# A change to a kernel

A Trainium2 kernel in raw Bass. Each change is traced through the code before it is run; then its result is given, and at the end why.

## The inputs

From the reference program:

~~~python
D_MODEL = 2048
BATCH = 1
SEQ = 256
DEPTH = 2
MEM_TOKENS = 256
EPS = 1e-6
ROPE_THETA = 10000.0
Q_BLOCK = 128
MLA_HEADS = D_MODEL // 256
QK_NOPE_DIM = 128
QK_ROPE_DIM = 64
QK_HEAD_DIM = QK_NOPE_DIM + QK_ROPE_DIM
V_HEAD_DIM = 128
Q_LORA_RANK = D_MODEL // 4
KV_LORA_RANK = D_MODEL // 8
MLA_WIDTH = MLA_HEADS * V_HEAD_DIM
CONV_WIDTH = D_MODEL // 4
CONV_K = 3
MEM_HEADS = 4
MEM_HEAD_DIM = D_MODEL // 16
MEM_WIDTH = MEM_HEADS * MEM_HEAD_DIM
MIX_WIDTH = MLA_WIDTH + CONV_WIDTH + MEM_WIDTH
IN_SPLITS = (Q_LORA_RANK, KV_LORA_RANK, QK_ROPE_DIM, CONV_WIDTH, CONV_WIDTH, CONV_WIDTH, MEM_WIDTH, MIX_WIDTH)
IN_COLS = Q_LORA_RANK + KV_LORA_RANK + QK_ROPE_DIM + 3 * CONV_WIDTH + MEM_WIDTH + MIX_WIDTH
DEPTH_2 = 1
GRID_W = 64
CTX_LEN = 256
N_MIXERS = 3
N_MOD = 6
MLP_HIDDEN = 4 * D_MODEL
NORM_EPS = 1e-6
FNET_GROUPS = 8
FNET_GROUP_DIM = D_MODEL // FNET_GROUPS
HGRN_EXPAND = 128
HGRN_HEADS = D_MODEL // HGRN_EXPAND
HGRN_DK = HGRN_EXPAND
HGRN_CHUNK = 16
def setup_inputs(seed=0):
    out = dict(first_inputs(seed))
    for name, value in second_inputs(seed + 1).items():
        if name != "x":
            out[name + "_2"] = value
    return out
def setup_inputs(seed=0):
    import zlib
    import numpy as np
    out = dict(_drawn_inputs(seed))
    spreads = {}
    factors = {'q_norm_g': 8.0, 'kv_norm_g': 8.0, 'mem_norm_g': 8.0, 'b_mod_2': 6.4, 'norm_g_2': 4.31}
    for name, (base, spread) in spreads.items():
        noise = np.random.default_rng([zlib.crc32(name.encode()), seed]).standard_normal(out[name].shape)
        drawn = base * np.exp(spread * noise) if base else spread * noise
        out[name] = __import__('jax').numpy.asarray(drawn.astype(out[name].dtype))
    for name, factor in factors.items():
        out[name] = (out[name] * factor).astype(out[name].dtype)
    return out
~~~

## The kernel

This version passes the check below. Parts that the changes do not touch are left out, as marked.

~~~python
from contextlib import ExitStack
import concourse.bass as bass
from concourse import mybir
F32 = mybir.dt.float32
F32R = mybir.dt.float32r
I32 = mybir.dt.int32
BF16 = mybir.dt.bfloat16
ALU = mybir.AluOpType
ACT = mybir.ActivationFunctionType
AX_X = mybir.AxisListType.X
P = 128
D = 2048
SEQ = 256
MT = SEQ // P
KT = D // P
DEPTH = 2
HEADS, NOPE, ROPE, VD = 8, 128, 64, 128
QHEAD = NOPE + ROPE
# ... lines 19 to 23 left out
EPS = 1e-6
# ... lines 25 to 45 left out
NG = len(GROUPS)
# ... lines 47 to 49 left out
H_AT = [2 * u for u in UNIT_AT]
# ... lines 51 to 56 left out
FN_H = DEPTH * LH
ML_H = FN_H + 32
END_H = ML_H + 4 * 64
# ... lines 60 to 70 left out
ACT0, DVE0 = act_reads(DEPTH - 1, NG - 1), dve_reads(DEPTH - 1, NG - 1)
DVE1 = DVE0 + 4
BY_TOKEN = (FN_H - 8, ML_H - 8, END_H - 8)
# ... lines 74 to 105 left out
def mod_slots():
# ... lines 107 to 115 left out
    for q in range(2):
        for s in range(64):
            if s % 8 in (2, 3, 5, 6) and (q or s > 8):
                yield ML_H + 64 * q + s
def may_sum(step):
    if step < FN_H:
        s = step % LH
        return 18 <= s < LH - 1 and s not in M3_BUSY and s - 1 not in M3_BUSY and step < BY_TOKEN[0] - 1
    if step < ML_H:
        return step < BY_TOKEN[1] - 1
    return 37 <= (step - ML_H) % 64 <= 44
MOD_LAST = [p[2] for p in MOD_PASS[1:]] + [MOD_UNITS]
GAP_PASS = 2
def pass_of(j):
    return max(c for c, p in enumerate(MOD_PASS) if p[2] <= j)
def mod_plan():
    units, sums, free = {}, {}, -1
    for step in mod_slots():
# ... lines 134 to 136 left out
        if len(units) == MOD_LAST[GAP_PASS]:
            free = ML_H + 8
# ... lines 139 to 143 left out
    return units, sums
MOD_AT, MOD_SUM = mod_plan()
assert len(MOD_AT) == MOD_UNITS and len(MOD_SUM) == len(MOD_PASS) - 1
MOD_END = {c: step for step, c in MOD_SUM.items()}
CV_AT = (4, 5, 9, 10)
# ... lines 149 to 155 stand in the diff
BY_DVE = (slice(768, 1408), slice(1408, D))
PI = 3.1415925
INV_TURN = 0.15915494309189535
ROUNDER = 12582912.0
TURN_PARTS = (6.28125, 0.001934051513671875, 1.255422830581665e-06, 2.430840251310684e-10)
def fourier_tiles(g):
    first = 8 * (g // 4) + g % 4
    return slice(first, first + 5, 4)
# ... lines 164 to 168 left out
def build_program(nc, x, memt, positions, small, w_in, w_uq, w_ukv, w_mk, w_mv, w_o, post_g,
# ... lines 170 to 172 left out
    with ctx:
        origin = nc.sbuf_base + (-nc.sbuf_base) % 64
        def at(name, shape, kb, dt=F32):
            return nc.alloc_sbuf_tensor_at(name, shape, dt, offset=origin + int(kb * 1024))
        def sem(name):
            return ctx.enter_context(nc.semaphore(name))
# ... lines 179 to 184 left out
        X = at("X", [P, MT, D], 112)
        A = 128
# ... lines 187 to 194 left out
        junk = at("junk", [P, D], A, BF16)
# ... lines 196 to 198 left out
        xn = at("xn", [P, MT, D], A + 12)
        csx = at("csx", [P, MT, SEQ], A + 36)
        otok = at("otok", [P, MT, D], A + 12)
# ... lines 202 to 225 left out
        post = at("post", [P, D], A + 44)
# ... lines 227 to 230 left out
        rowb = at("rowb", [P, D], A + 52)
# ... lines 232 to 236 left out
        fin = at("fin", [P, MT, D], A + 36)
        warm = at("warm", [P, SEQ], A + 54, F32R)
        modw = [at(f"modw{i}", [P, 1024], A + 61 + 4 * i) for i in range(MRING)]
        modacc = at("modacc", [P, 1024], A + 73)
        token_dft = at("token_dft", [P, MT, SEQ], A + 32)
# ... lines 242 to 247 stand in the diff
        sel = at("sel", [P, 8], m + 0.53125)
        gs = at("gs", [P, G_CONST], m + 0.5625)
        alike = at("alike", [P, 6 * P], A + 50)
        modT = at("modT", [P, NMOD * KT], m + 0.8125)
        ngs = at("ngs", [P, 4 * KT], m + 1.1875)
# ... lines 253 to 255 left out
        A2 = at("A2", [P, KT], m + 1.6875)
        cv = at("cv", [P, 3 * KT], m + 1.75)
        ropev = at("ropev", [P, 2], m + 1.9375)
        sc = at("sc", [P, 96], m + 1.96875)
        SS, MS, RS = 0, 4, 8
        LS, LM, LR = 12, 16, 20
        NM, RSUM, RINV = 24, 28, 32
# ... lines 263 to 268 stand in the diff
        flat_banks = banks.rearrange("p b n -> p (b n)")
        acc = [flat_banks[:, 1024 * i:1024 * (i + 1)] for i in range(2)]
        M = [banks[:, 4 + i, :] for i in range(4)]
        pair = [flat_banks[:, 1024 * i:1024 * (i + 1)] for i in range(4)]
        MODCOL = 480
        GAP_SUMS = banks[:, 1, 0:32]
        def bank(g):
            return banks[:, g, :]
        raw_in = [sem(f"raw_in{i}") for i in range(RAW)]
        tile_in = [sem(f"tile_in{i}") for i in range(3)]
        keys_copied, keys_scaled, values_scaled = map(sem, ("keys_copied", "keys_scaled", "values_scaled"))
        second_in = [sem(f"second_in{i}") for i in range(2)]
        third_in, second_hi, second_lo, warm_set = map(sem, ("third_in", "second_hi", "second_lo", "warm_set"))
        hi_ready, lo_ready, half_used = sem("hi_ready"), sem("lo_ready"), sem("half_used")
        acc_act, acc_dve = sem("acc_act"), sem("acc_dve")
        ident_in, small_in, post_in = map(sem, ("ident_in", "small_in", "post_in"))
        x_in = [sem(f"x_in{i}") for i in range(MT)]
        mem_in = [sem(f"mem_in{i}") for i in range(4)]
        memr_in = [sem(f"memr_in{i}") for i in range(2)]
        vec_in, rope_in, c_in, dft_in = map(sem, ("vec_in", "rope_in", "c_in", "dft_in"))
        ones_set, pow_set = sem("ones_set"), sem("pow_set")
        rope_step, ang_ready, sin_ready, c_exp, cv_step = map(sem, ("rope_step", "ang_ready", "sin_ready", "c_exp", "cv_step"))
        sq_step, pool_step = sem("sq_step"), sem("pool_step")
        mem_sq, mem_add, mem_sum, mem_ss, mem_rstd, mem_rot, mem_T, mem_row, mem_hi, mem_lo = map(sem, (
            "mem_sq", "mem_add", "mem_sum", "mem_ss", "mem_rstd", "mem_rot", "mem_T", "mem_row", "mem_hi", "mem_lo"))
        x_ss, x_rstd, x_xn, x_T, x_hi, x_lo = map(sem, ("x_ss", "x_rstd", "x_xn", "x_T", "x_hi", "x_lo"))
        LN = ("ss", "rstd", "norm", "T", "hi", "lo")
        lat = [{n: sem(f"{w}_{n}") for n in LN} for w in ("q", "kv")]
        rope_hi, rope_lo = sem("rope_hi"), sem("rope_lo")
        kpe_T, swap_in, rope_prod, rope_out, conv_step = map(sem, ("kpe_T", "swap_in", "rope_prod", "rope_out", "conv_step"))
        S_ready, mx_ready, nm_ready, exp_ready, inv_ready, P_ready, PT_done, PT_out, PV_done, o_out = map(sem, (
            "S_ready", "mx_ready", "nm_ready", "exp_ready", "inv_ready", "P_ready", "PT_done", "PT_out", "PV_done", "o_out"))
        g_tanh, y_val, y_hi, y_lo = map(sem, ("g_tanh", "y_val", "y_hi", "y_lo"))
        row_sq, o_ms, o_rstd, x_new, x_ms = map(sem, ("row_sq", "o_ms", "o_rstd", "x_new", "x_ms"))
        mod_in = [sem(f"mod_in{i}") for i in range(MRING)]
        mod_used, mod_T, mod_out = map(sem, ("mod_used", "mod_T", "mod_out"))
        r_ready, r_T, rows_ready, rows_out = map(sem, ("r_ready", "r_T", "rows_ready", "rows_out"))
        row_in = [sem(f"row_in{i}") for i in range(2)]
        token_done, row_out, x_part = map(sem, ("token_done", "row_out", "x_part"))
        csx_ready, ab_ps, ab_out, ab_val, ab_two, f_ps, f_pq, f_mix, f_hi, f_lo = map(sem, (
            "csx_ready", "ab_ps", "ab_out", "ab_val", "ab_two", "f_ps", "f_pq", "f_mix", "f_hi", "f_lo"))
        x2_xn, x2_T, x2_val, x2_hi, x2_lo = map(sem, ("x2_xn", "x2_T", "x2_val", "x2_hi", "x2_lo"))
        x_copied, x_sum, conv_in, conv_out = map(sem, ("x_copied", "x_sum", "conv_in", "conv_out"))
        sel_set, cv_T, cv_ready, a2_ready = map(sem, ("sel_set", "cv_T", "cv_ready", "a2_ready"))
        x2_T0, x2_T1, x2_hi0, x2_lo0 = map(sem, ("x2_T0", "x2_T1", "x2_hi0", "x2_lo0"))
        first_hi, first_lo = sem("first_hi"), sem("first_lo")
# ... lines 315 to 321 stand in the diff
            if u >= RAW:
                sp.wait_ge(half_used, 2 * (u - RAW) + 2)
            sp.dma_start(dst, src).then_inc(raw_in[u % RAW], 16)
        def loaded(step):
            u = step // 2
            return (third_in, 16) if step == 4 else (raw_in[u % RAW], 16 * (u // RAW + 1))
# ... lines 328 to 335 left out
        def hi_part(step, n):
            for i, s in enumerate(BY_TOKEN):
# ... lines 338 to 340 left out
        def split_hi(act, step):
# ... lines 342 to 344 left out
            if step >= HIR:
                act.wait_ge(half_used, free_after(step))
            nc.scalar.activation(hi_part(step, n), raw[u % RAW][:, (step % 2) * n:(step % 2) * n + n],
                                 ACT.Copy).then_inc(hi_ready, 1)
        def split_lo(dve, step):
            u, n = step // 2, half_of(step)
            dve.wait_ge(hi_ready, step + 1)
            part = slice((step % 2) * n, (step % 2) * n + n)
            nc.vector.tensor_tensor(wlo[u % RAW][:, part], raw[u % RAW][:, part],
                                    hi_part(step, n).bitcast(F32), ALU.subtract).then_inc(lo_ready, 1)
# ... lines 355 to 361 left out
        def fm_half(step, ps, act_in, cols, k0, nk, first, last, width, only=None):
# ... lines 363 to 372 left out
        def tm_half(step, ps, act_in, k0, nk, first, last, width, tokens=range(MT)):
# ... lines 374 to 386 left out
        def pair_of(o, hi, lo, k, narrow_first, first, last):
# ... lines 388 to 400 left out
        def pair_half(step, b0, k0, nk, first, last, only=None):
# ... lines 402 to 427 left out
        def mod(i):
            return modT[:, i * KT:(i + 1) * KT]
        def ng(i):
            return ngs[:, i * KT:(i + 1) * KT]
# ... lines 432 to 559 left out
        def _(act):
            def square(t, n):
                nc.scalar.activation(junk[:, :], X[:, t, :], ACT.Square, scale=D ** -0.5,
                                     accum_out=sc[:, SS + 2 + t:SS + 3 + t]).then_inc(sq_step, 1)
                act.wait_ge(sq_step, n)
            def row_square(tile, n, t):
                q = junk[:, t * 512 + 1024 * (n % 2):(t + 1) * 512 + 1024 * (n % 2)]
                nc.scalar.activation(q, tile, ACT.Square, scale=D ** -0.5,
                                     accum_out=sc[:, PS + PN * t + n:PS + PN * t + n + 1]).then_inc(row_sq, 1)
# ... lines 569 to 571 left out
            def x_squares(stage, t):
                for c in range(2):
                    act.wait_ge(x_new, 2 + 4 * stage + 2 * t + c + 1)
                    nc.scalar.activation(junk[:, 1024 * c:1024 * (c + 1)], X[:, t, 1024 * c:1024 * (c + 1)], ACT.Square, scale=D ** -0.5,
                                         accum_out=sc[:, XP + XN * t + c:XP + XN * t + c + 1]).then_inc(x_part, 1)
                act.wait_ge(x_part, 4 * stage + 2 * t + 2)
# ... lines 578 to 582 left out
            def round_mem(l, f):
# ... lines 584 to 589 left out
                nc.scalar.activation(memh[:, f % 8, :], mem_tile(l, f), ACT.Copy,
                                     scale=gs[:, KT + f:KT + f + 1]).then_inc(mem_hi, 1)
# ... lines 592 to 623 left out
            def ended(act, l, g):
# ... lines 625 to 628 left out
                if name == "mem":
                    for t in range(MT):
                        factor = sc[:, RS + t:RS + t + 1] if l else 1.0
                        w = nc.scalar.activation(mv[:, t, :], a[:, t * 512:(t + 1) * 512], ACT.Copy, scale=factor)
                    w.then_inc(acc_act, 1)
                if name in ("qlat", "kvlat"):
                    w, n = (0, QL) if name == "qlat" else (1, KVL)
                    for t in range(MT):
                        i = nc.scalar.activation(sqlat[:, t, 0:n], a[:, t * 512:t * 512 + n], ACT.Square, scale=n ** -0.5,
                                                 accum_out=sc[:, LS + 2 * w + t:LS + 2 * w + t + 1])
# ... lines 639 to 683 left out
            for l in range(DEPTH):
                base = l * LH
                for s in range(LH):
# ... lines 687 to 723 left out
                    if l == 0 and s == MSCALE_AT:
                        act.wait_ge(mem_rstd, 1)
                        act.wait_ge(acc_act, act_reads(0, 0))
# ... lines 727 to 729 left out
                    if l == 0 and s == MROW_AT + 1:
                        act.wait_ge(mem_T, 1)
                        nc.scalar.activation(mrow[:, :], M[1][:, 0:SEQ], ACT.Copy).then_inc(mem_row, 1)
                    for t in range(MT):
                        if s == X_SQ_AT[l][t]:
                            if l == 0:
                                act.wait_ge(x_in[t], 16)
                            else:
                                act.wait_ge(x_new, 2 * l - 1 + t)
# ... lines 739 to 741 left out
                    for h in range(NH):
                        b = h % 2
                        if s == QK_AT[h]:
                            act.wait_ge(nm_ready, l * NH + h + 1)
                            scale = float(QHEAD if h < HEADS else P) ** -0.5
                            for t in range(MT):
                                w = nc.scalar.activation(prob[:, b, t, :], M[b][:, t * SEQ:(t + 1) * SEQ], ACT.Exp, scale=scale,
                                                         bias=sc[:, NM + 2 * b + t:NM + 2 * b + t + 1],
                                                         accum_out=sc[:, RSUM + 2 * b + t:RSUM + 2 * b + t + 1])
                            w.then_inc(exp_ready, 1)
                        if s == QK_AT[h] + PT_LAG:
                            act.wait_ge(PT_done, l * NH + h + 1)
                            nc.scalar.activation(flat(probT[:, :, :]), M[2], ACT.Copy).then_inc(PT_out, 1)
                        if s == QK_AT[h] + PV_LAG:
                            act.wait_ge(PV_done, l * NH + h + 1)
                            nc.scalar.activation(O[:, h if h < HEADS else h + CT, :], M[3][:, 0:SEQ], ACT.Copy).then_inc(o_out, 1)
# ... lines 758 to 761 left out
                    if X_T_AT[l] <= s < X_T_AT[l] + KT // 2:
                        for f in (2 * (s - X_T_AT[l]), 2 * (s - X_T_AT[l]) + 1):
                            act.wait_ge(x_T, l * KT + f + 1)
                            nc.scalar.activation(Hhi[:, f, :], M[f % 4][:, 0:SEQ], ACT.Copy,
                                                 scale=gs[:, f:f + 1]).then_inc(x_hi, 1)
# ... lines 767 to 780 left out
                    if l == DEPTH - 1 and s == GATE_ROW[2]:
                        act.wait_ge(r_T, 1)
                        nc.scalar.activation(rows[0][:, :], M[0][0:KT, 0:P], ACT.Copy).then_inc(rows_ready, 1)
# ... lines 784 to 786 left out
                    for i in range(8):
                        g = G_OF["gate"] + i
                        if s == H_AT[g + 1] + 1:
                            act.wait_ge(acc_dve, dve_reads(l, g))
                            nc.scalar.activation(xhalf[acc_of(g)][:, :, :], gate[:, i % 2 * 2:i % 2 * 2 + 2, :], ACT.Tanh, scale=0.5).then_inc(g_tanh, 1)
                    for i in range(4):
                        if s == H_AT[G_OF["gate"] + 2 * i + 2] + 2:
                            act.wait_ge(y_val, l * 4 + i + 1)
                            part = GATE_PART[i]
                            nc.scalar.activation(Yhi[:, 4 * part:4 * part + 4, :], gate[:, :, :], ACT.Copy).then_inc(y_hi, 1)
                    for h in range(NH):
                        b = h % 2
                        if s == QK_AT[h] + 1:
                            act.wait_ge(inv_ready, l * NH + h + 1)
                            for t in range(MT):
                                w = nc.scalar.activation(prob[:, b, t, :], prob[:, b, t, :], ACT.Copy,
                                                         scale=sc[:, RINV + 2 * b + t:RINV + 2 * b + t + 1])
                            w.then_inc(P_ready, 1)
            for t in range(MT):
                token_end(0, t)
                row_square(acc[acc_of(NG - 1)][:, t * 512:(t + 1) * 512], 3, t)
                x_squares(0, t)
            for s in range(AHEAD):
                split_hi(act, FN_H + s)
            act.wait_ge(row_sq, 2 * 4 * DEPTH)
            act.sem_inc(acc_act, 1)
            for g in range(KT // 2):
                act.wait_ge(ab_ps, g + 1)
                for f in (2 * g, 2 * g + 1):
                    w = nc.scalar.activation(AB[:, f, :], bank(g)[:, f % 2 * SEQ:(f % 2 + 1) * SEQ], ACT.Copy, scale=A1[:, f:f + 1])
                w.then_inc(ab_out, 1)
            for g in range(KT // 2 + 2):
                if g in (4, 8):
                    split_hi(act, FN_H + AHEAD + g // 8)
                if g >= 2:
                    act.wait_ge(f_mix, g - 1)
                    nc.scalar.activation(Hhi[:, fourier_tiles(g - 2), :], mix[:, g % 2, :, :], ACT.Copy).then_inc(f_hi, 1)
# ... lines 824 to 832 stand in the diff
                    row_squares([acc[n % 2][:, t * 512:(t + 1) * 512] for t in range(MT)], n)
                    act.wait_ge(row_sq, 2 * (4 * DEPTH + n) + 2)
                    act.sem_inc(acc_act, 1)
# ... lines 836 to 843 stand in the diff
            act.sem_inc(acc_act, 1)
            def x2_value(p):
                act.wait_ge(x2_T, p)
                if p >= 2:
                    act.wait_ge(x2_lo, p - 1)
                for f in (2 * p, 2 * p + 1):
                    nc.scalar.activation(vtmp[:, f % 4, :], x2_place(f), ACT.Identity, scale=A2[:, f:f + 1],
                                         bias=modT[:, 3 * KT + f:3 * KT + f + 1]).then_inc(x2_val, 1)
            def x2_round(p):
                act.wait_ge(x2_val, 2 * p + 2)
                nc.scalar.activation(Hhi[:, 2 * p:2 * p + 2, :], vtmp[:, 2 * p % 4:2 * p % 4 + 2, :], ACT.Copy).then_inc(x2_hi, 1)
            act.wait_ge(a2_ready, 1)
            for f, turned, rounded in ((0, x2_T0, x2_hi0), (1, x2_T1, x2_hi)):
                act.wait_ge(turned, 1)
                nc.scalar.activation(vtmp[:, f, :], x2_place(f), ACT.Identity, scale=A2[:, f:f + 1],
                                     bias=modT[:, 3 * KT + f:3 * KT + f + 1]).then_inc(x2_val, 1)
                act.wait_ge(x2_val, f + 1)
                nc.scalar.activation(Hhi[:, f, :], vtmp[:, f, :], ACT.Copy).then_inc(rounded, 1)
            for p in range(1, AHEAD):
                x2_value(p)
                if p == 1:
                    split_hi(act, ML_H + 2)
                x2_round(p)
            def whole_squares(j):
                act.wait_ge(acc_dve, DVE1 + 12 + j + 1)
                row_squares([otok[:, t, j * 512:(j + 1) * 512] for t in range(MT)], j)
            for q in range(4):
                base = ML_H + 64 * q
                for s in range(64):
# ... lines 873 to 879 left out
                    if s in (8, 16, 24, 32):
                        j = s // 8 - 1
                        act.wait_ge(half_used, base + s)
                        nc.scalar.activation(cross[:, :, :], banks[:, 4 * (j % 2):4 * (j % 2) + 4, SEQ:], ACT.Copy).then_inc(m_cross, 1)
                        act.wait_ge(m_sq, 4 * q + j + 1)
                        nc.scalar.activation(Yhi[:, 4 * j:4 * j + 4, :], sqr[:, :, :], ACT.Copy).then_inc(m_hi, 1)
                    if q == 2 and s == 40:
                        act.wait_ge(r_T, 2)
                        nc.scalar.activation(rows[1][:, :], M[3][0:KT, 0:P], ACT.Copy).then_inc(rows_ready, 1)
                        write_row(1)
                    if q == 2 and s == 43:
                        spread_row(1)
                    if q == 3 and s in (41, 49, 61):
                        whole_squares((s - 41) // 8)
            for t in range(MT):
# ... lines 895 to 905 stand in the diff
            def tt(o, a, b, op):
                return nc.vector.tensor_tensor(o, a, b, op)
            def step(ins, n):
                ins.then_inc(rope_step, 1)
                dve.wait_ge(rope_step, n)
            n_rope = 5 + len(TURN_PARTS)
            def angles(part_of):
                if part_of == 0:
# ... lines 914 to 916 left out
                    step(nc.vector.tensor_scalar(cosT[:, :], sinT[:, :], INV_TURN, ROUNDER, ALU.mult, ALU.add), 3)
                    step(nc.vector.tensor_scalar(cosT[:, :], cosT[:, :], ROUNDER, None, ALU.subtract), 4)
                    return
                for i, part in enumerate(TURN_PARTS):
                    step(nc.vector.scalar_tensor_tensor(sinT[:, :], cosT[:, :], -part, sinT[:, :], ALU.mult, ALU.add), 5 + i)
# ... lines 922 to 927 left out
            def residual(n):
                for t in range(MT):
                    nc.vector.scalar_tensor_tensor(X[:, t, :], otok[:, t, :], sc[:, OR + t:OR + t + 1], X[:, t, :],
                                                   ALU.mult, ALU.add).then_inc(x_new, 1)
                dve.wait_ge(x_new, 2 * n + 2)
            def token_residual(stage, t, a, gain):
                dve.wait_ge(row_sq, 2 * (4 * (DEPTH + stage) - 1) + t + 1)
                nc.vector.tensor_reduce(sc[:, OM + t:OM + t + 1], sc[:, PS + PN * t:PS + PN * t + PN], AX_X, ALU.add).then_inc(o_ms, 1)
                tt(otok[:, t, 1536:], a[:, t * 512:(t + 1) * 512], gain[:, 1536:], ALU.mult).then_inc(row_out, 1)
                dve.wait_ge(row_out, 2 * stage + t + 1)
                dve.wait_ge(o_rstd, DEPTH - 1 + 2 * stage + t + 1)
                for c in (slice(0, D // 2), slice(D // 2, D)):
                    nc.vector.scalar_tensor_tensor(X[:, t, c], otok[:, t, c], sc[:, OR + t:OR + t + 1], X[:, t, c],
                                                   ALU.mult, ALU.add).then_inc(x_new, 1)
# ... lines 942 to 951 stand in the diff
                    dve.wait_ge(row_sq, squared + t + 1)
                    w = tt(otok[:, t, n * 512:(n + 1) * 512], a[:, t * 512:(t + 1) * 512], gain[:, n * 512:(n + 1) * 512], ALU.mult)
                return w
            def row_sums():
                return nc.vector.tensor_reduce(sc[:, OM:OM + 2], sc[:, PS:PS + MT * PN].rearrange("p (t n) -> p t n", t=MT), AX_X, ALU.add)
            def mod_unit(at_step):
# ... lines 958 to 969 left out
                else:
                    dve.wait_ge(mod_used, j)
                    nc.vector.scalar_tensor_tensor(modacc[:, :], modw[j % MRING][:, :], co, modacc[:, :],
                                                   ALU.mult, ALU.add).then_inc(mod_used, 1)
            def mod_added(at_step):
                if at_step - 1 in MOD_SUM:
                    c = MOD_SUM[at_step - 1]
                    mods_added(c, M[3][:, MODCOL:MODCOL + 8 * MOD_PASS[c][1]])
            def mods_added(c, sums):
                col, groups, _ = MOD_PASS[c]
                dve.wait_ge(mod_T, c + 1)
                cols = modT[:, col // P:col // P + 8 * groups].rearrange("p (e t) -> p e t", e=groups)
                tt(cols, sums.rearrange("p (t e) -> p e t", e=groups), cols, ALU.add).then_inc(mod_out, 1)
# ... lines 983 to 997 left out
            def wo_ended(l, i):
                dve.wait_ge(post_in, 16 * l + 16)
                scaled_rows(acc[acc_of(G_OF["wo"] + i)], post, i, 2 * (4 * l + i)).then_inc(acc_dve, 1)
            def gate_ended(l, i, part_of):
# ... lines 1002 to 1006 left out
                if part_of == 0:
                    if i >= 2:
                        dve.wait_ge(y_lo, l * 4 + i // 2)
                    tt(two, halves_of(g), xhalf[acc_of(g)][:, :, :], ALU.add).then_inc(acc_dve, 1)
                if part_of == 1:
                    dve.wait_ge(g_tanh, 8 * l + i + 1)
                    nc.vector.scalar_tensor_tensor(two, xhalf[acc_of(g)][:, :, :], 1.0, two, ALU.add, ALU.mult).then_inc(x_sum, 1)
# ... lines 1014 to 1031 left out
            def ended(l, g):
# ... lines 1033 to 1035 left out
                if g in DVE_READS and name != "mem":
                    dve.wait_ge(half_used, l * LH + H_AT[g + 1])
                if name == "uq":
                    dve.wait_ge(swap_in, 5 * l + i + 2)
                    o = qpe[:, i, :]
                    tt(o, a[:, 512:768], cosT[:, :], ALU.mult).then_inc(acc_dve, 1)
                    tt(swap[:, :], swap[:, :], sinT[:, :], ALU.mult).then_inc(rope_prod, 1)
                    dve.wait_ge(rope_prod, 5 * l + i + 2)
                    tt(o, o, swap[:, :], ALU.add).then_inc(rope_out, 1)
# ... lines 1045 to 1089 left out
            for l in range(DEPTH):
                base = l * LH
                for s in range(LH):
# ... lines 1093 to 1129 left out
                    for h in range(NH):
# ... lines 1131 to 1139 left out
                        if s == QK_AT[h] + 1:
                            dve.wait_ge(exp_ready, n)
                            nc.vector.reciprocal(sc[:, RINV + 2 * b:RINV + 2 * b + 2], sc[:, RSUM + 2 * b:RSUM + 2 * b + 2]).then_inc(inv_ready, 1)
# ... lines 1143 to 1148 left out
                    if l == 0 and s in MADD_AT:
# ... lines 1150 to 1153 left out
                        tt(flat(msq[:, 0:4, :]), flat(msq[:, 0:4, :]), flat(msq[:, 4 * i:4 * i + 4, :]), ALU.add).then_inc(mem_add, 1)
                        if i == 3:
                            for n, half in ((3, 2), (4, 1)):
                                dve.wait_ge(mem_add, n)
                                tt(flat(msq[:, 0:half, :]), flat(msq[:, 0:half, :]), flat(msq[:, half:2 * half, :]), ALU.add).then_inc(mem_add, 1)
                    if l == 0 and s == MSUM_AT:
                        dve.wait_ge(mem_sum, 1)
                        nc.vector.tensor_scalar(sc[:, SS:SS + 2], M[0][:, 0:2], 1.0 / D, None, ALU.mult).then_inc(mem_ss, 1)
# ... lines 1162 to 1167 left out
                    if s == MK_END:
                        if l == 0:
                            dve.wait_ge(keys_copied, 1)
                            dve.sem_inc(acc_dve, 1)
                        else:
                            dve.wait_ge(half_used, base + s)
                            tt(mkT[:, :, :], acc[0].rearrange("p (t n) -> p t n", n=SEQ),
                               mrow[:, :].unsqueeze(1).broadcast_to([P, MH, SEQ]), ALU.mult).then_inc(acc_dve, 1)
# ... lines 1176 to 1179 left out
                    for t in range(MT):
                        if s == X_N_AT[l][t]:
                            dve.wait_ge(x_rstd, l + 1)
                            nc.vector.tensor_scalar(xn[:, t, :], X[:, t, :], sc[:, RS + 2 + t:RS + 3 + t], None, ALU.mult).then_inc(x_xn, 1)
# ... lines 1184 to 1207 left out
                    if l == DEPTH - 1 and s == GATE_ROW[0]:
                        dve.wait_ge(mod_out, 2)
                        tt(R[:, 0:KT], mod(2), ng(1), ALU.mult).then_inc(r_ready, 1)
                        nc.vector.scalar_tensor_tensor(A1[:, :], mod(1), 1.0, ng(0), ALU.add, ALU.mult)
                        nc.vector.tensor_scalar(S1[:, :], mod(0), float(SEQ), None, ALU.mult)
# ... lines 1213 to 1216 left out
            dve.wait_ge(acc_dve, DVE0 - 1)
            dve.wait_ge(dft_in, 48)
            for t in range(MT):
                token_residual(0, t, acc[acc_of(NG - 1)], post)
                token_norm(0, t)
                nc.vector.tensor_scalar(csx[:, t, :], token_dft[:, t, :], sc[:, RS + 2 + t:RS + 3 + t], None, ALU.mult).then_inc(csx_ready, 1)
            dve.wait_ge(row_out, 2)
            dve.sem_inc(acc_dve, 1)
            def feature_halves(g):
                dve.wait_ge(ab_val, g + 1)
                of = fourier_tiles(g).start
                tt(UV[:, of, :], AB[:, 2 * g, :], AB[:, 2 * g + 1, :], ALU.add)
                tt(UV[:, of + 4, :], AB[:, 2 * g, :], AB[:, 2 * g + 1, :], ALU.subtract).then_inc(ab_two, 1)
            def mixed(g):
# ... lines 1231 to 1235 left out
                even, odd = both[:, :, 1:P], both[:, :, P + 1:]
                nc.vector.tensor_copy(both_out[:, :, 0:P + 1:P], both[:, :, 0:P + 1:P])
                tt(both_out[:, :, 1:P], even, odd, ALU.subtract)
                tt(both_out[:, :, SEQ - 1:P:-1], even, odd, ALU.add).then_inc(f_mix, 1)
            def mixed_rest(g):
# ... lines 1241 to 1246 stand in the diff
                feature_halves(g)
                if g in (5, 6):
                    mixed(g - 5)
            for g in (2, 3):
                mixed_rest(g - 2)
                mixed(g)
            for g in (2, 4, 6):
                mixed_rest(g)
                mixed_rest(g + 1)
                split_lo(dve, FN_H + 2 + g // 2 - 1)
# ... lines 1257 to 1259 left out
            for s in range(32):
                mod_added(FN_H + s)
                if FN_H + s + AHEAD < ML_H and s >= 2:
                    split_lo(dve, FN_H + s + AHEAD)
                mod_step(FN_H + s)
                if s and s % 8 == 0:
                    i = s // 8 - 1
# ... lines 1267 to 1283 stand in the diff
                tt(Hlo[:, 2 * p:2 * p + 2, :], vtmp[:, 2 * p % 4:2 * p % 4 + 2, :], Hhi[:, 2 * p:2 * p + 2, :].bitcast(F32),
                   ALU.subtract).then_inc(x2_lo, 1)
# ... lines 1286 to 1291 stand in the diff
                    split_lo(dve, ML_H + 2)
            def final_gain(j):
                if j == 0:
                    dve.wait_ge(row_in[1], 16)
                dve.wait_ge(acc_dve, DVE1 + 12 + j + 1)
                for t in range(MT):
                    c = slice(j * 512, (j + 1) * 512)
                    w = tt(fin[:, t, c], otok[:, t, c], rowb[:, c], ALU.mult)
                w.then_inc(fin_step, 1)
            for q in range(4):
                base = ML_H + 64 * q
                for s in range(65 if q < 3 else 64):
                    if s < 64:
                        mod_added(base + s)
                    if s < 64 and base + s + AHEAD < END_H:
                        split_lo(dve, base + s + AHEAD)
# ... lines 1308 to 1311 left out
                    if q == 2 and s == 2:
                        dve.wait_ge(mod_out, 4)
                        tt(R[:, KT:], mod(5), ng(3), ALU.mult).then_inc(r_ready, 1)
                    if q == 3 and s in (42, 50, 61):
                        final_gain((s - 42) // 8 if s < 61 else 2)
                    if s in (8, 16, 24, 32):
# ... lines 1318 to 1320 left out
                        tt(pre[:, :, :], banks[:, 4 * (j % 2):4 * (j % 2) + 4, 0:SEQ], cross[:, :, :], ALU.add).then_inc(m_pre, 1)
# ... lines 1322 to 1327 left out
                    if s in (40, 48, 56, 64):
                        j = s // 8 - 5
                        dve.wait_ge(half_used, base + s)
                        part = otok[:, :, j * 512:(j + 1) * 512]
                        mine = pair[j].rearrange("p (t n) -> p t n", t=MT)
                        if q == 0:
                            nc.vector.tensor_copy(part, mine).then_inc(acc_dve, 1)
                        else:
                            dve.wait_ge(acc_dve, DVE1 + 4 * q)
                            tt(part, mine, part, ALU.add).then_inc(acc_dve, 1)
            dve.wait_ge(acc_dve, DVE1 + 12)
            dve.wait_ge(fin_step, 3)
            last = slice(3 * 512, D)
            for t in range(MT):
                if t == 0:
                    dve.wait_ge(token_done, 3)
                else:
                    dve.wait_ge(half_used, END_H)
                tt(otok[:, t, last], pair[3][:, t * 512:(t + 1) * 512], otok[:, t, last], ALU.add).then_inc(row_out, 1)
                dve.wait_ge(row_out, 4 + t + 1)
                tt(fin[:, t, last], otok[:, t, last], rowb[:, last], ALU.mult).then_inc(fin_step, 1)
                dve.wait_ge(row_sq, 2 * (4 * DEPTH + 4 + 3) + t + 1)
                nc.vector.tensor_reduce(sc[:, OM + t:OM + t + 1], sc[:, PS + PN * t:PS + PN * t + PN], AX_X, ALU.add).then_inc(o_ms, 1)
                dve.wait_ge(fin_step, 3 + t + 1)
                dve.wait_ge(o_rstd, DEPTH - 1 + 4 + t + 1)
                for c in (BY_DVE if t else LAST):
                    nc.vector.scalar_tensor_tensor(X[:, t, c], fin[:, t, c], sc[:, OR + t:OR + t + 1], X[:, t, c],
                                                   ALU.mult, ALU.add).then_inc(x_new, 1)
        @block.tensor
        def _(pe):
# ... lines 1358 to 1394 left out
            def mod_sums(c, sums):
                groups = MOD_PASS[c][1]
                pe.wait_ge(mod_used, MOD_LAST[c])
                pe.wait_ge(sel_set, 1)
                own = sel[:, 0:4] if groups == 4 else sel[:, 4:6]
                for t in range(8):
                    i = mm(sums[:, groups * t:groups * (t + 1)], modacc[:, t * P:(t + 1) * P], own, True, True)
                i.then_inc(mod_T, 1)
            for l in range(DEPTH):
                base = l * LH
                for s in range(LH if l + 1 < DEPTH else LH - 8):
# ... lines 1406 to 1513 left out
                    first, last = s == H_AT[g], s == H_AT[g + 1] - 1
# ... lines 1515 to 1517 left out
                    if name == "mem":
# ... lines 1519 to 1523 left out
                        if step < 2:
                            first_tile(2 * step)
                            first_tile(2 * step + 1).then_inc(half_used, 1)
                            continue
                        if step == 2:
                            second_tile(0)
                            second_tile(1).then_inc(half_used, 1)
# ... lines 1531 to 1537 left out
                        w.then_inc(half_used, 1)
                        continue
                    if first and g == 1:
                        pe.wait_ge(acc_dve, dve_reads(l, 0))
                    if first and g > 1:
                        of = max(g - 2, 0)
                        if of in ACT_READS:
                            pe.wait_ge(acc_act, act_reads(l, of))
                        if of and of in DVE_READS:
                            pe.wait_ge(acc_dve, dve_reads(l, of))
# ... lines 1548 to 1565 left out
                    w.then_inc(half_used, 1)
            def by_token(stage, ps, act_in):
                for t in range(MT):
                    for i in range(8):
                        step = BY_TOKEN[stage] + i
                        if t == 0:
                            if stage == 0:
                                pe.wait_ge(y_lo, (DEPTH - 1) * 4 + GATE_PART.index(i // 2) + 1)
                            pe.wait_ge(lo_ready, step + 1)
                        w = tm_half(step, ps, act_in, 2 * i, 2, i == 0, i == 7, 512, [t])
                        if t:
                            w.then_inc(half_used, 1)
                        elif i == 7:
                            w.then_inc(token_done, 1)
            pe.wait_ge(acc_act, act_reads(DEPTH - 1, NG - 3))
            pe.wait_ge(acc_dve, dve_reads(DEPTH - 1, NG - 3))
            by_token(0, acc[acc_of(NG - 1)], (Yhi, Ylo))
            even, odd = slice(0, P + 1), slice(P + 1, SEQ)
            pe.wait_ge(acc_dve, DVE0 - 1)
            pe.wait_ge(rows_ready, 1)
            sums_read(FN_H)
            for t in range(MT):
                pe.wait_ge(csx_ready, t + 1)
                for g in (0, 1, 4, 5, 6, 7, 2, 3) if t == 0 else range(KT // 2):
                    if t == 0 and g in (2, 3):
                        pe.wait_ge(row_out, g - 1)
                    for j in range(2):
                        f = 2 * g + j
                        o = bank(g)[:, j * SEQ:(j + 1) * SEQ]
                        rows_of = X[:, t, f * P:(f + 1) * P]
# ... lines 1596 to 1598 left out
            for g in range(KT // 2):
                pe.wait_ge(ab_two, g + 1)
                for j in range(2):
                    o = bank(g)[:, j * SEQ:(j + 1) * SEQ]
# ... lines 1603 to 1605 left out
            for s in range(24):
                n = s // 8
                step = FN_H + s
                if step in MOD_SUM:
                    pe.wait_ge(f_pq, KT // 2)
                    mod_sums(MOD_SUM[step], M[3][:, MODCOL:])
                if s % 8 == 0:
                    if n < 2:
                        pe.wait_ge(f_pq, 2 * n + 2)
                    else:
                        pe.wait_ge(acc_act, ACT0 + n - 1)
                        pe.wait_ge(acc_dve, DVE0 + n - 1)
                if s < 8:
                    pe.wait_ge(f_lo, 4 * (s // 4) + 2 * (s % 2) + 2)
                pe.wait_ge(lo_ready, step + 1)
                tm_half(step, acc[n % 2], (Hhi, Hlo), 2 * (s % 8), 2, s % 8 == 0, s % 8 == 7, 512).then_inc(half_used, 1)
            def x2_tile(f, t):
                return nc.tensor.transpose(x2_place(f)[:, t * P:(t + 1) * P], xn[:, t, f * P:(f + 1) * P], ident[:, :])
            pe.wait_ge(acc_act, ACT0 + 2)
# ... lines 1625 to 1635 stand in the diff
            x2_tile(0, 1).then_inc(x2_T0, 1)
            for f in range(2, 8):
                if f == 4:
                    pe.wait_ge(x2_xn, 4)
                w = x2_tile(f, 1)
# ... lines 1641 to 1644 left out
            for q in range(4):
                for s in range(64 if q < 3 else 56):
                    n = s // 8
                    step = ML_H + 64 * q + s
                    if step in MOD_SUM:
                        pe.wait_ge(m_pre, 4 * q + 4)
                        mod_sums(MOD_SUM[step], M[3][:, MODCOL:])
                    if q == 2 and s == 38:
                        pe.wait_ge(m_pre, 4 * q + 4)
                        pe.wait_ge(r_ready, 2)
                        nc.tensor.transpose(M[3][0:KT, 0:P], R[:, KT:], ident[:, :]).then_inc(r_T, 1)
                    if s % 8 == 0:
                        if n < 2:
                            if q:
                                pe.wait_ge(acc_dve, DVE1 + 4 * (q - 1) + 2 * n + 2)
# ... lines 1660 to 1675 left out
                    if n < 4:
                        if step == ML_H:
# ... lines 1678 to 1685 left out
                    w.then_inc(half_used, 1)
                    if q == 0 and s < 4:
                        pe.wait_ge(x2_xn, 2 + len(XN_PART))
# ... lines 1689 to 1691 left out
                                w = x2_tile(f, t)
                        w.then_inc(x2_T, 1)
            pe.wait_ge(m_pre, 16)
            by_token(2, pair[3], (Yhi, Ylo))
            pe.wait_ge(acc_dve, DVE1 + 12 + 1)
# ... lines 1697 to 1703 stand in the diff
    import numpy as np
    import concourse.bacc as bacc
    from concourse.bass_utils import run_bass_kernel_spmd
    a = {k: np.asarray(v) for k, v in inputs.items()}
    def fm(v):
        return np.ascontiguousarray(np.moveaxis(v.reshape(*v.shape[:-1], -1, P), -1, -2))
    pad = np.zeros((DEPTH, P, G_CONST - C_CONV - 3 * CT), np.float32)
    conv = np.moveaxis(a["conv_w"].reshape(DEPTH, 3, CT, P), (1, 2, 3), (3, 2, 1)).reshape(DEPTH, P, 3 * CT)
# ... lines 1712 to 1719 left out
    uq = a["w_uq"].reshape(DEPTH, QL, HEADS // 2, 2, QHEAD)
    uq = np.concatenate([uq[..., :NOPE].reshape(DEPTH, QL, HEADS // 2, 2 * NOPE),
                         uq[..., NOPE:].reshape(DEPTH, QL, HEADS // 2, 2 * ROPE)], axis=3).reshape(DEPTH, QL, HEADS * QHEAD)
# ... lines 1723 to 1734 left out
    out = nc.dram_tensor("out_0", [SEQ, D], F32, kind="ExternalOutput").ap()
# ... lines 1736 to 1738 left out
~~~

## The check

Each version is built for the chip and then run in the instruction-level simulator with its race detector on. The run must end, and the outputs must be finite and agree with the reference within bounds. A version can fail by a data race, a semaphore race, a deadlock, NaN or inf, wrong values, a read of memory that it has not written, or a refusal by the build. The simulator fills memory that was never written with NaN and refuses most reads of bytes that still belong to an earlier tile. The race detector takes semaphore waits and drains, with what follows from them, as order. Queue order serves between TensorE's matmuls and transposes, except in the row-tile case below; on another engine it does not order a compute instruction's write after an earlier compute instruction's read, whatever the distance. It also counts as data races, when nothing orders them, two engines on one PSUM bank and 32-partition quadrant, reads included; two matmuls from different row tiles of one tiling mode into one bank and quadrant; and two Pool instructions in which different Q7 cores both read or both write the same 16 partitions, the cores being counted from each operand's start partition. A wait on an engine's compute instruction covers its earlier compute instructions. Most reads of SBUF or PSUM bytes last written under another tensor's name are refused, padding included.

## Change 1, to the kernel above

~~~diff
--- before.py
+++ after.py
@@ -149,7 +149,7 @@
 ANG_AT = (6, 8, 12, 15)
 GATE_ROW = (114, 116, 118, 121)
 assert MOD_END[1] < LH + GATE_ROW[0] and max(step for step, j in MOD_AT.items() if j < MOD_LAST[GAP_PASS]) < BY_TOKEN[1]
-IDLE = 17
+IDLE = 4
 XN_PART = (slice(0, 512), slice(512, 1024), slice(1024, D))
 LAST = (slice(0, D // 2), slice(D // 2, 3 * D // 4), slice(3 * D // 4, D))
 BY_PE = (slice(0, 512), slice(512, 768))
@@ -242,6 +242,7 @@
         feature_dft = at("feature_dft", [P, 2, SEQ], A + 34)
         early = [at(f"early{i}", [P, 4, 1024], kb, F32R) for i, kb in enumerate((0, 32, 0))]
         m = A + 77
+        dotted = at("dotted", [P, 3 * 512], 48)
         diag = at("diag", [P, P], A + 52)
         ident = at("ident", [P, P], m)
         ones = at("ones", [P, 8], m + 0.5)
@@ -263,6 +264,7 @@
         OM, OR = 46, 48
         POW, EPSC, MX = 50, 52, 54
         PS, PN, XP, XN = 64, 5, 80, 3
+        OO, XO = 88, 92
         cvx = at("cvx", [P, 96], m + 2.34375)
         assert origin + (m + 2.71875) * 1024 <= nc.sbuf_top
         banks = ctx.enter_context(nc.psum_tensor("banks", [P, 8, 512], F32))
@@ -315,7 +317,7 @@
         mem_first = [sem(f"mem_first{i}") for i in range(3)]
         m_cross, m_pre, m_sq, m_hi, m_lo = map(sem, ("m_cross", "m_pre", "m_sq", "m_hi", "m_lo"))
         fin_step, stored = sem("fin_step"), sem("stored")
-        row_diag, row_summed, row_left = sem("row_diag"), sem("row_summed"), sem("row_left")
+        row_done, row_summed, new_ms = sem("row_done"), sem("row_summed"), sem("new_ms")
         def flat(ap):
             return ap.rearrange("p h n -> p (h n)")
         def load_unit(sp, u, dst, src):
@@ -824,9 +826,15 @@
                 if g < KT // 2:
                     act.wait_ge(f_ps, g + 1)
                     nc.scalar.activation(flat(pq[:, g % 2, :, :]), bank(g), ACT.Copy).then_inc(f_pq, 1)
+            def out_square(c, i):
+                nc.scalar.activation(junk[:, c], otok[:, 1, c], ACT.Square, scale=D ** -0.5,
+                                     accum_out=sc[:, OO + i:OO + i + 1]).then_inc(row_done, 1)
             for s in range(32):
                 if FN_H + s + AHEAD < ML_H and s >= 2:
                     split_hi(act, FN_H + s + AHEAD)
+                if s == 27:
+                    act.wait_ge(acc_dve, DVE0 + 3)
+                    out_square(slice(0, 1536), 0)
                 if s and s % 8 == 0:
                     n = s // 8 - 1
                     act.wait_ge(half_used, FN_H + s)
@@ -836,8 +844,11 @@
             for t in range(MT):
                 token_end(1, t)
                 row_square(acc[1][:, t * 512:(t + 1) * 512], 3, t)
-                x_squares(1, t)
-                if t == 0:
+                if t:
+                    act.wait_ge(row_out, 4)
+                    out_square(slice(1536, D), 1)
+                else:
+                    x_squares(1, t)
                     split_hi(act, ML_H)
                     split_hi(act, ML_H + 1)
             act.wait_ge(row_sq, 2 * 4 * (DEPTH + 1))
@@ -895,11 +906,11 @@
                 act.wait_ge(row_out, 4 + t + 1)
                 row_square(otok[:, t, 1536:], 3, t)
             act.wait_ge(o_rstd, DEPTH - 1 + 4 + 2)
-            nc.scalar.activation(diag[:, :], ident[:, :], ACT.Copy, scale=sc[:, OR + 1:OR + 2]).then_inc(row_diag, 1)
+            nc.scalar.activation(diag[:, :], ident[:, :], ACT.Copy, scale=sc[:, OR + 1:OR + 2]).then_inc(row_done, 1)
             for i, c in enumerate(BY_PE):
                 act.wait_ge(row_summed, i + 1)
-                nc.scalar.activation(X[:, 1, c], bank(i)[:, 0:c.stop - c.start], ACT.Copy).then_inc(row_left, 1)
-                act.wait_ge(row_left, i + 1)
+                nc.scalar.activation(X[:, 1, c], bank(i)[:, 0:c.stop - c.start], ACT.Copy).then_inc(row_done, 1)
+                act.wait_ge(row_done, 3 + i + 1)
                 act.dma_start(out[P:2 * P, c], X[:, 1, c]).then_inc(stored, 16)
         @block.vector
         def _(dve):
@@ -942,10 +953,6 @@
             def token_norm(stage, t):
                 dve.wait_ge(x_part, 4 * stage + 2 * t + 2)
                 nc.vector.tensor_reduce(sc[:, MS + 2 + t:MS + 3 + t], sc[:, XP + XN * t:XP + XN * t + XN], AX_X, ALU.add).then_inc(x_ms, 1)
-                if stage == 1 and t == MT - 1:
-                    mods_added(GAP_PASS, GAP_SUMS)
-                    dve.wait_ge(mod_out, GAP_PASS + 1)
-                    nc.vector.scalar_tensor_tensor(A2[:, :], mod(4), 1.0, ng(2), ALU.add, ALU.mult).then_inc(a2_ready, 1)
                 dve.wait_ge(x_rstd, DEPTH + 2 * stage + t + 1)
             def scaled_rows(a, gain, n, squared):
                 for t in range(MT):
@@ -1241,6 +1248,13 @@
                 dve.wait_ge(f_hi, g + 1)
                 two = fourier_tiles(g)
                 tt(Hlo[:, two, :], mix[:, g % 2, :, :], Hhi[:, two, :].bitcast(F32), ALU.subtract).then_inc(f_lo, 1)
+            def out_products(c, i):
+                nc.vector.scalar_tensor_tensor(dotted[:, 0:c.stop - c.start], otok[:, 1, c], 2.0 / D, X[:, 1, c], ALU.mult, ALU.mult,
+                                               accum_out=sc[:, XO + i:XO + i + 1]).then_inc(new_ms, 1)
+            def new_x(c):
+                return nc.vector.scalar_tensor_tensor(X[:, 1, c], otok[:, 1, c], sc[:, OR + 1:OR + 2], X[:, 1, c], ALU.mult, ALU.add)
+            def scaled_x(t, c):
+                nc.vector.tensor_scalar(xn[:, t, c], X[:, t, c], sc[:, RS + 2 + t:RS + 3 + t], None, ALU.mult).then_inc(x2_xn, 1)
             split_lo(dve, FN_H)
             split_lo(dve, FN_H + 1)
             for g in range(KT // 2):
@@ -1267,17 +1281,46 @@
                     if i == 0:
                         dve.wait_ge(row_in[0], 16)
                     scaled_rows(acc[i % 2], rowb, i, 2 * (4 * DEPTH + i)).then_inc(acc_dve, 1)
+                if s == 26:
+                    dve.wait_ge(acc_dve, DVE0 + 3)
+                    out_products(slice(0, 1536), 0)
             dve.wait_ge(acc_dve, DVE0 + 3)
-            for t in range(MT):
-                if t:
-                    split_lo(dve, ML_H)
-                token_residual(1, t, acc[1], rowb)
-                if t:
-                    split_lo(dve, ML_H + 1)
-                token_norm(1, t)
-                for c in XN_PART if t else (slice(0, D // 2), slice(D // 2, D)):
-                    nc.vector.tensor_scalar(xn[:, t, c], X[:, t, c], sc[:, RS + 2 + t:RS + 3 + t], None, ALU.mult).then_inc(x2_xn, 1)
+            token_residual(1, 0, acc[1], rowb)
+            token_norm(1, 0)
+            for c in (slice(0, D // 2), slice(D // 2, D)):
+                scaled_x(0, c)
+            split_lo(dve, ML_H)
+            last = slice(1536, D)
+            dve.wait_ge(half_used, BY_TOKEN[1] + 8)
+            tt(otok[:, 1, last], acc[1][:, 512:1024], rowb[:, last], ALU.mult).then_inc(row_out, 1)
+            dve.wait_ge(row_sq, 2 * (4 * (DEPTH + 1) - 1) + 2)
+            nc.vector.tensor_reduce(sc[:, OM + 1:OM + 2], sc[:, PS + PN:PS + 2 * PN], AX_X, ALU.add).then_inc(o_ms, 1)
             dve.wait_ge(row_out, 4)
+            out_products(last, 1)
+            mods_added(GAP_PASS, GAP_SUMS)
+            dve.wait_ge(mod_out, GAP_PASS + 1)
+            nc.vector.scalar_tensor_tensor(A2[:, :], mod(4), 1.0, ng(2), ALU.add, ALU.mult).then_inc(a2_ready, 1)
+            dve.wait_ge(new_ms, 2)
+            dve.wait_ge(row_done, 2)
+            pair_of = sc[:, OO:OO + 8].rearrange("p (w n) -> p w n", w=2)
+            nc.vector.tensor_reduce(pair_of[:, :, 2], pair_of[:, :, 0:2], AX_X, ALU.add).then_inc(new_ms, 1)
+            dve.wait_ge(new_ms, 3)
+            dve.wait_ge(o_rstd, DEPTH - 1 + 4)
+            factor, ms = sc[:, OR + 1:OR + 2], sc[:, MS + 3:MS + 4]
+            nc.vector.scalar_tensor_tensor(sc[:, OO + 3:OO + 4], sc[:, OO + 2:OO + 3], factor, sc[:, XO + 2:XO + 3],
+                                           ALU.mult, ALU.add).then_inc(new_ms, 1)
+            dve.wait_ge(new_ms, 4)
+            nc.vector.scalar_tensor_tensor(ms, sc[:, OO + 3:OO + 4], factor, ms, ALU.mult, ALU.add).then_inc(new_ms, 1)
+            dve.wait_ge(new_ms, 5)
+            nc.vector.tensor_scalar(ms, ms, EPS, None, ALU.max).then_inc(x_ms, 1)
+            new_x(XN_PART[0]).then_inc(x_new, 1)
+            dve.wait_ge(x_rstd, DEPTH + 4)
+            dve.wait_ge(x_new, 9)
+            scaled_x(1, XN_PART[0])
+            new_x(XN_PART[1]).then_inc(new_ms, 1)
+            dve.wait_ge(new_ms, 6)
+            scaled_x(1, XN_PART[1])
+            new_x(slice(1024, 1536)).then_inc(new_ms, 1)
             dve.sem_inc(acc_dve, 1)
             def x2_rest(p):
                 dve.wait_ge(x2_hi, p + 1)
@@ -1286,6 +1329,12 @@
             for f, rounded, left in ((0, x2_hi0, x2_lo0), (1, x2_hi, x2_lo)):
                 dve.wait_ge(rounded, 1)
                 tt(Hlo[:, f, :], vtmp[:, f, :], Hhi[:, f, :].bitcast(F32), ALU.subtract).then_inc(left, 1)
+                if f == 0:
+                    new_x(slice(1536, D)).then_inc(x_new, 1)
+                    dve.wait_ge(x_new, 10)
+                    dve.wait_ge(new_ms, 7)
+                    scaled_x(1, XN_PART[2])
+                    split_lo(dve, ML_H + 1)
             for p in range(1, AHEAD):
                 x2_rest(p)
                 if p == 1:
@@ -1625,11 +1674,11 @@
             pe.wait_ge(acc_dve, DVE0 + 2)
             by_token(1, acc[1], (Hhi, Hlo))
             pe.wait_ge(acc_dve, DVE0 + 3)
+            pe.wait_ge(acc_act, ACT0 + 3)
+            mod_sums(GAP_PASS, GAP_SUMS)
             pe.wait_ge(x2_xn, 1)
             for f in range(8):
                 x2_tile(f, 0)
-            pe.wait_ge(acc_act, ACT0 + 3)
-            mod_sums(GAP_PASS, GAP_SUMS)
             for i in range(IDLE):
                 mm(banks[:, 2 * (i % 2), :], Hhi[:, 0, 0:P], Hhi[:, 0:2, :], True, True)
             pe.wait_ge(x2_xn, 3)
@@ -1697,7 +1746,7 @@
             for i, c in enumerate(BY_PE):
                 mm(bank(i)[:, 0:c.stop - c.start], ident[:, :], X[:, 1, c], True, False)
             pe.wait_ge(fin_step, 3)
-            pe.wait_ge(row_diag, 1)
+            pe.wait_ge(row_done, 3)
             for i, c in enumerate(BY_PE):
                 mm(bank(i)[:, 0:c.stop - c.start], diag[:, :], fin[:, 1, c], False, True).then_inc(row_summed, 1)
 def kernel(**inputs):
~~~

### Trace

1. The diff, in order.
   - `IDLE` goes from 17 to 4: fewer filler matmuls into banks 0 and 2.
   - `dotted`, 6 KiB at kb 48 to 54, is new. `sc` gains columns `OO` = 88 and `XO` = 92.
   - `row_diag` and `row_left` become `row_done`; `new_ms` is new.
   - ACT: `out_square` on `otok[:, 1, 0:1536]` at s == 27, and on 1536:2048 in place of `x_squares(1, 1)`. The tail counts `row_done`.
   - DVE: `mods_added` leaves `token_norm`. `out_products`, `new_x` and `scaled_x` are new; out_products(0:1536) runs at s == 26. Token 1's residual and norm are written out by hand.
   - DVE: the last quarter of `X` is finished after the first `Hlo` tile.
   - PE: `mod_sums(GAP_PASS, GAP_SUMS)` moves before `x2_tile(f, 0)`. The final wait becomes `row_done` 3.

2. `row_done`: out_square gives 1, then 2; diag gives 3; the two copies give 4 and 5. DVE waits 2, PE waits 3, and ACT waits `3 + i + 1` = 4 and 5. All increments come from ACT in queue order, so the counts agree.

3. `x_new`: 2 after the layer residual, 6 after stage 0, and 8 after token 0 of stage 1. `new_x(XN_PART[0])` gives 9 and the last quarter gives 10, the old total. `x_squares(1, 0)` waits 7 and 8. `new_ms`: two products give 1 and 2, the reduce 3, the two combines 4 and 5, the middle parts 6 and 7. The waits 2, 3, 4, 5, 6, 7 match.

4. Algebra: the new mean square is factor² · sum(otok²)/D + 2 · factor · sum(otok·X)/D + the old mean square. `OO + 2` times factor plus `XO + 2`, times factor plus `ms`, gives that. `ms` is `sc[:, MS+3]`, left by stage 0's `token_norm`. Whether the pool code alters it in place is in left-out lines. Columns 88 to 95 fit in 96, and `XP` ends at 85.

5. Does the local name `pair_of` shadow the builder's function? It is bound inside the vector body only; the PE body keeps the outer function. No fault there.

6. `junk` at s == 27: out_square writes 0:1536, then `row_square(…, 3, 0)` writes 1024:1536. Is the first ordered? The DVE split_lo indices (+2 to +4 before the loop, +2+AHEAD in it) give AHEAD = 3, so at s = 28 ACT issues split_hi(FN_H + 31) after out_square. DVE's split_lo waits on that `hi_ready`, PE waits `lo_ready` for step ML_H - 1, and only then does token 0 of `by_token` finish, which is the data that row_square reads. The chain covers out_square.

7. PE order: `acc_act` reaches ACT0 + 3 with n = 2 inside the loop, so the earlier wait is no deadlock. Bank 1 was last read for n = 2, covered by ACT0+3 and DVE0+3. The old order wrote `GAP_SUMS` after the eight token-0 transposes, so their places do not include those columns. The full place map is left out.

8. Token 1, DVE side. Old `token_residual` opened with `dve.wait_ge(row_sq, 2 * (4 * (DEPTH + stage) - 1) + t + 1)`, for stage 1 and t = 1 a wait for 24, and only afterwards read the accumulator. The new order is:
   `dve.wait_ge(half_used, BY_TOKEN[1] + 8)`
   `tt(otok[:, 1, last], acc[1][:, 512:1024], rowb[:, last], ALU.mult).then_inc(row_out, 1)`
   `dve.wait_ge(row_sq, …+ 2)`, that is 24.
   The read of `acc[1][:, 512:1024]` now precedes the row_sq wait.

9. Token 1, ACT side: `token_end(1, 1)`, then `row_square(acc[1][:, 512:1024], 3, 1)`, which makes row_sq 24. `acc[1]` is flat columns 1024 to 2047, banks 2 and 3, so columns 512:1024 are bank 3, all 128 partitions. Both engines read bank 3 across the same four quadrants.

10. Can something else order the two reads? DVE before its read waits for half_used = ML_H (PE's end) and, earlier, `x_rstd` for token 0, which rests on `x_squares(1, 0)`. It also runs `split_lo(dve, ML_H)`, whose hi half ACT issues before `row_square(…, 3, 1)`. Each covers ACT only up to before that row_square. `split_lo(dve, ML_H + 1)` moved later and its split_hi also precedes the row_square. No DVE wait covers row_sq 24.

11. The other direction: could the left-out body of `token_end` make ACT wait for DVE's `row_out` 4? It is called for stage 0 too, where row_out for token t is incremented only after DVE has row_sq for token t. The same form of wait would stop stage 0 in the passing version. ACT's printed `act.wait_ge(row_out, 4)` stands after row_square, before out_square. The Trainium skill, in its PSUM page, states that ScalarE-read with VectorE-read on one bank and quadrant raises a collision, and the check counts reads too. Both start from the same PE completion, so they meet in practice as well.

12. A second place: `out_square(slice(1536, D), 1)` writes `junk[:, 1536:2048]`, the bytes just written by `row_square(…, 3, 1)`, since 512 + 1024 = 1536. The wait on row_out 4 does not cover row_sq 24, as DVE increments row_out before waiting on row_sq. The order of these two ACT writes rests on the queue alone; whether the detector minds is not stated.

13. Other accesses: `X[:, 1, :]` is read by out_products and then written by new_x; the wait for new_ms 2 separates them. `dotted` is written twice, with the half_used chain between, and never read. What else lives at kb 48 to 54 is left out. `scaled_x` for part 2 waits x_new 10 and new_ms 7, covering both pieces of `X`.

14. Weighing: counts, algebra and the deadlock questions hold on the printed lines. The unordered pair of reads on bank 3, ACT's row_square against DVE's product for token 1, exists on every schedule, because the row_sq wait that used to precede the DVE read now follows it. The junk overwrite and the unseen bytes under `dotted` are weaker. The forecast is a data race reported as a PSUM bank conflict at the end of the middle stage.

Verdict before the run: it fails with a data race (chance of passing: 6 in 100).

### Result

The version failed with a data race.

~~~text
PsumBankConflict: PSUM bank conflict (core 0): Activation READ(banks) and the earlier DVE READ(banks) both use PSUM bank 3, partitions 0-31, and nothing orders them: the earlier instruction is DVE instruction #912 and engine Activation is only synchronized with DVE instructions through #907.
Prior Instruction I-6028 : DVE TensorTensor wait:S[half_used]>=320 out=[dt.float32@otok_79_set+3584:[[4096, 128], [1, 512]]] in=[dt.float32@banks_set+1536:[[4096, 128], [1, 512]], dt.float32@rowb_109_set+1536:[[2048, 128], [1, 512]]] op=AluOpType.mult  update:S[row_out]++1
Current Instruction I-3069 : ACT Activation wait:S[half_used]>=320 out=[dt.bfloat16@junk_72_set+1536:[[2048, 128], [1, 512]], dt.float32@sc_142_set+72:[[96, 128], [1, 1]]] in=[dt.float32@banks_set+1536:[[4096, 128], [1, 512]], 0, 0.02209708691207961, 0] func=ActivationFunctionType.Square  update:S[row_sq]++1
~~~

## Trying a fix

Step 8 found this, with steps 9 and 10. I-6028 is the DVE product (`row_out`) and I-3069 the ACT `row_square` (`row_sq`), both waiting only for `half_used` 320 on bank 3. The `row_sq` wait for 24 must precede the product; that also makes `row_out` 4 order step 12's junk writes.

~~~diff
--- before.py
+++ after.py
@@ -1293,6 +1293,6 @@
             last = slice(1536, D)
             dve.wait_ge(half_used, BY_TOKEN[1] + 8)
+            dve.wait_ge(row_sq, 2 * (4 * (DEPTH + 1) - 1) + 2)
             tt(otok[:, 1, last], acc[1][:, 512:1024], rowb[:, last], ALU.mult).then_inc(row_out, 1)
-            dve.wait_ge(row_sq, 2 * (4 * (DEPTH + 1) - 1) + 2)
             nc.vector.tensor_reduce(sc[:, OM + 1:OM + 2], sc[:, PS + PN:PS + 2 * PN], AX_X, ALU.add).then_inc(o_ms, 1)
             dve.wait_ge(row_out, 4)
~~~

ACT's read of bank 3 now completes before DVE's read, and no count changes. ACT reaches `row_square` before its own wait for `row_out` 4, as the failing message's `half_used` wait allows, so no cycle arises. The remaining risk is a fault hidden so far: the bytes under `dotted`, the bank of the token 0 transposes while DVE reads `GAP_SUMS`, or the reuse of `ms`. The printed order elsewhere holds, so passing is more likely than not. Chance of passing: 78 in 100.

The patched version passed the check.

The run confirms that the message's conflict is gone and that no count, value or second race stops the check; the patched version was not run on a chip. The patch cures the fault by putting the `row_sq` wait, which stood after DVE's read, back before it. It gives up the overlap of DVE's product with ACT's square on bank 3. The `half_used` wait now adds no order, since ACT's square already rests on it.

## Why change 1 failed

The deciding rule stands in the check: two engines on one PSUM bank and quadrant need an order, reads included, and a common start is none. Before the change, `token_residual` waited for `row_sq` at its head, so ACT's square had completed before DVE touched the accumulator.

A chip could be harmed too. The Trainium skill's PSUM page reports that overlapping ScalarE and VectorE reads of one bank and quadrant raise `PSUM_COLLISION` and mostly return wrong data. That these two overlap in time on a chip is likely, since one event releases both; not run.

The trace in hindsight. The forecast was right. Steps 8 to 10 decided it, and they hold. Step 12's doubt, `junk[:, 1536:2048]` written twice, is gone in the patched version: there `row_out` 4 comes after `row_sq` 24. The message does not show whether the detector would have objected. The passing run supports, for the simulator, the counts in steps 2 and 3, the algebra in step 4 within the check's bounds, and the use of `dotted` in step 13. Step 7's place map, step 11's `token_end` body and step 13's neighbours of `dotted` rested on left-out lines.

To carry over. When a shared helper is unrolled and a PSUM read is hoisted above a semaphore wait, check whether that wait was what kept the read apart from another engine's read of the same bank and quadrant, even though neither writes there.
